# A change to a kernel

A Trainium2 kernel in raw Bass. Each change is traced through the code before it is run; then its result is given, and at the end why.

## The inputs

From the reference program:

~~~python
D_MODEL = 1024
BATCH = 1
SEQ = 512
DEPTH = 1
SSD_HEADS = 8
SSD_HEAD_DIM = 64
SSD_D = SSD_HEADS * SSD_HEAD_DIM
SSD_GROUPS = 2
SSD_STATE = 128
SSD_CONV = 4
SSD_CHUNK = 128
SSD_CONV_DIM = SSD_D + 2 * SSD_GROUPS * SSD_STATE
SSD_COLS = SSD_D + SSD_CONV_DIM + SSD_HEADS
RWKV_HEADS = 8
RWKV_HEAD_DIM = 64
RWKV_D = RWKV_HEADS * RWKV_HEAD_DIM
DECAY_LORA = 64
AAA_LORA = 64
GATE_LORA = 128
RWKV_COLS = 3 * RWKV_D + DECAY_LORA + AAA_LORA + GATE_LORA
RWKV_GN_EPS = 64e-5
D_MIX = SSD_D + RWKV_D
D_IN = SSD_COLS + RWKV_COLS
D_FF = 2816
FFN_CONV = 3
NORM_EPS = 1e-6
D_BRANCH = 512
N_BRANCHES = 3
EPS = 1e-6
GMLP_CHUNK = 128
GMLP_GROUPS = 4
GMLP_GDIM = D_BRANCH // GMLP_GROUPS
GLA_HEADS = 4
GLA_DK = D_BRANCH // 2 // GLA_HEADS
GLA_DV = D_BRANCH // GLA_HEADS
GLA_GATE_RANK = 16
GLA_GATE_TAU = 16.0
GLA_CHUNK = 64
DSA_HEADS = 4
DSA_HDIM = D_BRANCH // DSA_HEADS
DSA_IDX_HEADS = 4
DSA_IDX_DIM = 64
DSA_QBLOCK = 128
DSA_TOPK_MAX = 256
N_BUCKETS = 32
N_GROUPS = 4
def setup_inputs(seed=0):
    out = dict(first_inputs(seed))
    for name, value in second_inputs(seed + 1).items():
        if name != "x":
            out[name + "_2"] = value
    return out
def setup_inputs(seed=0):
    import zlib
    import numpy as np
    out = dict(_drawn_inputs(seed))
    spreads = {}
    factors = {'ssd_conv_b': 2.832,
     'rwkv_w2': 8.0,
     'rwkv_a0': 3.484,
     'rwkv_k_k': 3.451,
     'rwkv_ln_w': 3.072,
     'rwkv_ln_b': 6.892,
     'ffn_conv_b': 3.131,
     'b_mod_2': 4.463,
     'g_norm1_2': 3.131,
     'g_norm2_2': 3.572,
     'gmlp_ln_g_2': 8.0,
     'gmlp_ln_b_2': 27.74,
     'gmlp_b_s_2': 7.537,
     'gla_w_gate2_2': 4.394,
     'gla_b_gate_2': 8.0,
     'gla_norm_g_2': 8.0,
     'dsa_qnorm_g_2': 8.0,
     'dsa_knorm_g_2': 8.0,
     'rel_bias_2': 7.124,
     'b_branch_gate_2': 8.0,
     'b_group_2': 33.08,
     'b_router_2': 37.333}
    for name, (base, spread) in spreads.items():
        noise = np.random.default_rng([zlib.crc32(name.encode()), seed]).standard_normal(out[name].shape)
        drawn = base * np.exp(spread * noise) if base else spread * noise
        out[name] = __import__('jax').numpy.asarray(drawn.astype(out[name].dtype))
    for name, factor in factors.items():
        out[name] = (out[name] * factor).astype(out[name].dtype)
    return out
~~~

## The kernel

This version passes the check below. Parts that the changes do not touch are left out, as marked.

~~~python
from contextlib import ExitStack
import numpy as np
import concourse.bass as bass
from concourse import mybir
F32 = mybir.dt.float32
F32R = mybir.dt.float32r
I32 = mybir.dt.int32
ALU = mybir.AluOpType
ACT = mybir.ActivationFunctionType
AX = mybir.AxisListType
T = 512
P = 128
NT = T // P
# ... lines 14 to 36 left out
XS, BM, CM, DT, WA, GL, RR, KK_, VV, ZZ, N_PROJ = 0, 4, 6, 8, 9, 10, 11, 15, 19, 23, 28
# ... lines 38 to 44 left out
CONSTS, N_CONST = layout(
    [("ident", P), ("ones", P), ("blk64", P), ("flip", P), ("strict64", P), ("incl64", P), ("incl128", P),
     ("level0t", P)] + [(f"level{k}", P) for k in range(7)] +
    [("carry64", T), ("carry128", T), ("sel16", NE * P), ("bucket", 2 * T), ("neg128", P)])
SMALL, N_SMALL = layout(
    [("g_pre_mix", KT), ("g_post_mix", KT), ("g_pre_ffn", KT), ("g_post_ffn", KT),
     ("conv_w", 4 * 8), ("conv_b", 8), ("dt_bias", 1), ("a_log", 1), ("d_skip", 4), ("ssd_norm", 4),
     ("mu", 14), ("w0", 4), ("a0", 4), ("k_k", 4), ("k_a", 4), ("r_k", 4), ("ln_w", 4), ("ln_b", 4),
# ... lines 53 to 60 left out
def build(nc, units, fixed, x, skew, out):
    ctx = ExitStack()
    with ctx:
# ... lines 64 to 76 left out
        def sem(name):
            if name not in sems:
                sems[name] = ctx.enter_context(nc.semaphore(name))
            return sems[name]
        def C(name, rows=P, a=0, b=None):
            o, w = CONSTS[name]
            return fix[0:rows, C0 + o + a:C0 + o + (w if b is None else b)]
        def S(name, j=0, n=1, rows=P):
            o, _ = SMALL[name]
            return fix[0:rows, S0 + o + j:S0 + o + j + n]
# ... lines 87 to 100 left out
        def bank_of(what, k=0):
            return place[what, k][0]
        def filled(eng, what, k=0, it=None):
            b, n, per = place[what, k]
            eng.wait_ge(full[b], n + 1 if it is None else it * per + (n + 1))
        def emptied(eng, what, k=0, it=None):
            b, n, per = place[what, k]
            eng.wait_ge(free[b], n + 1 if it is None else it * per + (n + 1))
        def freed(what, k=0):
# ... lines 110 to 113 left out
            def link(self, ins):
                self.n += 1
                ins.then_inc(self.sem, 1)
                self.eng.wait_ge(self.sem, self.n if self.it is None else self.it * self.per + self.n)
# ... lines 118 to 123 left out
        def part(name, off, cols, base=None):
            return nc.alloc_sbuf_tensor_at(name, [P, cols], F32R, offset=(arena_at if base is None else base) + 4 * off)
# ... lines 126 to 144 left out
        YM = N_PROJ * PADW
        WK = YM + 8 * T
        def proj(t, r0=0, r1=P, shift=0):
# ... lines 148 to 154 left out
        w_in1 = Weights("w_in1", WK + 4096)
# ... lines 156 to 176 left out
        k_strict, k_incl, k_level0t = [C(name, b=CH) for name in ("strict64", "incl64", "level0t")]
        k_ident, k_level0, k_level5 = [C(name, a=CH) for name in ("strict64", "incl64", "level0t")]
# ... lines 179 to 260 left out
        one_ka = small(4)
# ... lines 262 to 264 left out
        sel4 = small(1)
# ... lines 266 to 281 left out
        token = small(4).bitcast(I32)
# ... lines 283 to 298 left out
        def _(pe):
            chunk = [0]
            def mm(o, l, r, start=True, stop=True):
                return nc.tensor.matmul(o, l, r, start=start, stop=stop)
            def tr(o, i):
                k = i.shape[0]
                return nc.tensor.transpose(o, i, C("ident", k, 0, k))
# ... lines 306 to 313 left out
            def take(weights, it=None, per=0):
                q = chunk[0]
                chunk[0] += 1
                pe.wait_ge(sem("split_ready"), q + 1 if it is None else it * per + (q + 1))
                return weights.slot(q)
            def norm_sum(what, srcs, ones, ready, b=4):
                o = open_(what, 0, b)
                for k, src in enumerate(srcs):
                    pe.wait_ge(*ready(k))
                    last = mm(o, ones, src, k == 0, k == len(srcs) - 1)
                close(last, what)
            n_rs = [0]
            def token_sums(what, srcs, ready, b=4):
                o = open_(what, 0, b)
                for k, src in enumerate(srcs):
                    pe.wait_ge(*ready(k))
                    for j in range(4):
                        last = mm(o[32 * j:32 * j + 32, 0:P], C("ones", P, 0, 32), src[:, j * P:(j + 1) * P],
                                  k == 0, k == len(srcs) - 1)
                close(last, what)
            def spread_rs(what, b=4):
                n_rs[0] += 1
                pe.wait_ge(sem("rstd_ready"), n_rs[0])
                o = open_(("rs", what), 0, b)
                for j in range(4):
                    last = mm(o[:, j * P:(j + 1) * P], C("ident", P, 32 * j, 32 * j + 1).to_broadcast([P, P]), v_rs[:, 0:P])
                close(last, ("rs", what))
            def tile_of(w, nk, width, col, rhs, o, first, ready=None):
                hi, lo = [part_.rearrange("p (k c) -> p k c", k=nk) for part_ in w]
                c = slice(col, col + P)
                for k in range(nk):
                    if ready:
                        pe.wait_ge(sem(ready), k + 1)
                    begun = mm(o, hi[:, k, c], rhs.hi(k), k == 0, False)
                    if first and k == 0:
                        begun.then_inc(sem("split_used"), 1)
# ... lines 350 to 357 stand in the diff
                    t0 += 1
            def modulation(i):
                if i:
                    emptied(pe, "mod_rows", i - 1)
                    if i == 1:
                        pe.wait_ge(sem("sel_ready"), 1)
                    for j in range(2):
                        c = MOD_COLS + 2 * (i - 1) + j
                        last = mm(PSB[7][:, c:c + 1], mod_rows[:, j * P:(j + 1) * P], sel4[:, :])
                    if i == N_MOD1:
                        last.then_inc(sem("mod_ready"), 1)
                        return
                rows_of_unit(i, W_MOD_UNIT + i, 7)
            def rows_of_unit(i, u, b):
                pe.wait_ge(sem(f"weights{u % RING}_loaded"), 16 * (u // RING + 1))
                w = ring[:, u % RING, :].rearrange("p (k c) -> p k c", k=KT)
                o = open_("mod_rows", i, b)
                for r in range(2):
                    for j in range(4):
                        k = 2 * j + r
                        last = mm(o[32 * j:32 * j + 32, 0:256], csil[:, k:k + 1].to_broadcast([P, 32]), w[:, k, :],
                                  r == 0, r == 1)
                close(last, "mod_rows", i)
            def last_rows(g, j):
                rows_of_unit(N_MOD1 + 2 * g + j, W_MOD2_UNITS[g] + j, 5 + j)
            def last_columns(g):
                o = open_("mod_columns", g, 7)
                for j in range(2):
                    emptied(pe, "mod_rows", N_MOD1 + 2 * g + j)
                    for c in range(2):
                        last = mm(o[:, 2 * j + c:2 * j + c + 1], mod_rows2[g][j][:, c * P:(c + 1) * P], sel4[:, :])
                close(last, "mod_columns", g)
            pe.wait_ge(sem("ident_loaded"), 16)
            pe.wait_ge(sem("x_loaded"), 16 * NT)
            for k in range(KT):
                o = open_("x", k, k % 4)
                for t in range(NT):
                    last = tr(o[:, t * P:(t + 1) * P], A(XT + t * D + k * P, P))
# ... lines 396 to 408 stand in the diff
                o = open_("xs_tm", t, t)
                for k in range(4):
                    last = tr(o[:, k * P:(k + 1) * P], proj(XS + k)[:, t * P:(t + 1) * P])
                close(last, "xs_tm", t)
            def prepare(m, step, b):
                c = slice(m * P, (m + 1) * P)
                if step == 1:
                    pe.wait_ge(sem("tanh_ready"), 1)
                    close(mm(open_("a_low", m, b), M("wa2", CH, P)[:, c], proj(WA, CH, P)), "a_low", m)
                if step == 2:
                    close(mm(open_("w_low", m, b), M("wa2", 0, CH)[:, c], A(TW, T, 0, CH)), "w_low", m)
                if step == 3:
                    pe.wait_ge(sem("sq_kk"), m + 1)
                    o = open_("kk_sums", m, b)
                    for t in range(NT):
                        last = mm(o[:, 2 * t:2 * t + 2], pr_P[:, t * P:(t + 1) * P], C("blk64")[:, 0::CH])
                    close(last, "kk_sums", m)
                if step == 4:
                    norm_sum(f"sum_bonus{m}", [pr_INV], C("blk64"), lambda _: (sem("bonus_in"), m + 1), b)
                if step == 5:
                    pe.wait_ge(sem("kk_rs_ready"), m + 1)
                    o = open_("kk_rs", m, b)
                    for t in range(NT):
                        for e in range(2):
                            last = mm(o[rows_of(e), t * P:(t + 1) * P], kk_rs[:, 2 * t + e:2 * t + e + 1].to_broadcast([P, CH]),
                                      C("ident"))
                    close(last, "kk_rs", m)
            prepare(0, 1, 4)
            for i in range(2):
                o = open_("b_tm", i, 5 + i)
                for t in range(2):
                    for g in range(2):
                        last = tr(o[:, (t * 2 + g) * P:(t * 2 + g + 1) * P],
# ... lines 442 to 459 left out
            def cs_row(h):
                close(mm(open_("cs_row", h, 5 + h % 2), C("sel16", 8, h * P, (h + 1) * P), ym(5, 0, 8)), "cs_row", h)
            o = open_("chunk_decay", 0, 7)
            for h in range(8):
                last = mm(o[:, h * NT:(h + 1) * NT], C("sel16", 8, h * P, (h + 1) * P), ym(5, 0, 8)[:, P - 1::P])
# ... lines 465 to 509 left out
            for m in range(4):
                pe.wait_ge(sem("pair_ready"), m + 1)
                o = open_("last_decay", m, 0)
                for e in range(2):
                    for i in range(2):
                        last = mm(o[rows_of(i), e * NT:(e + 1) * NT], C("ident")[:, rows_of(e)],
# ... lines 516 to 609 left out
                for e in range(2):
                    for i in range(2):
                        mm(c8(o)[rows_of(i), 4 * e:4 * e + 4, :], C("ident")[:, rows_of(e)], chunks(proj(RR + m), i), True, False)
# ... lines 613 to 640 left out
            def sum_y(m):
                emptied(pe, ("rwkv_y", 0), m)
                norm_sum(f"sum_y{m}", [ew(m)], C("blk64"),
                         lambda _: (freed(("rwkv_y", 1), m), place[("rwkv_y", 1), m][1] + 1), 4 + m % 2)
            for m in range(4):
# ... lines 646 to 650 left out
                for t in range(NT):
                    for i in range(2):
                        q, cn = rows_of(i), 2 * t + i
                        for e in range(2):
                            b = 4 * e + t
                            last = mm(c8(o[i])[rows_of(e), t, :], C("ident")[q, q], c8(proj(KK_ + m))[q, b, :], True, cn == 0)
# ... lines 657 to 668 left out
            for m in range(4):
                pe.wait_ge(sem("sq_y"), m + 1)
                for t in range(NT):
                    c = 2 * (m * NT + t)
                    last = mm(o[:, c:c + 2], proj(VV + m)[:, t * P:(t + 1) * P], C("blk64")[:, 0::CH])
            close(last, "head_squares")
            pe.wait_ge(sem("head_rs_ready"), 1)
            for m in range(4):
                o = open_("y_rs", m, m)
                for t in range(NT):
                    for e in range(2):
                        c = 2 * (m * NT + t) + e
                        last = mm(o[e * CH:(e + 1) * CH, t * P:(t + 1) * P],
                                  head_rs[:, c:c + 1].to_broadcast([P, CH]), C("ident"))
# ... lines 683 to 686 left out
            project("mix", 4, w_out1, y1, ready="y_ready")
            def sums(what, names, ready):
                token_sums(what, names, lambda k: (sem(ready), k + 1))
# ... lines 690 to 696 left out
            def up(kind, phase, sub, it=None, ready=None):
                for i in range(4):
# ... lines 699 to 701 left out
                    close(tile_of(w, KT, P, 0, in_ff, o, True, None if i else ready), kind + "_up", k)
# ... lines 703 to 711 left out
            def gated(kind, n):
# ... lines 713 to 720 left out
                chunk[0] += 12 * (times - 1)
# ... lines 722 to 725 left out
            up("ffn", "first", 0, ready="ffn_in_ready")
# ... lines 727 to 732 left out
            for i in range(2):
                close(mm(open_("bias_row", i, 6 + i)[0:4, :], S("rel_bias", 0, 4), C("bucket", P, i * T, (i + 1) * T)),
# ... lines 735 to 738 left out
            project("p2", 1, w_in2, in2, MISC, ready="h_ready")
# ... lines 740 to 742 left out
            project("p2", 4, w_in2, in2)
# ... lines 744 to 748 left out
            project("p2", 3, w_in2, in2, 8)
            norm_sum("gmlp_mean", [p2(AV + k) for k in range(4)], C("ones"), lambda k: (free[bank_of("p2", AV + k)], place["p2", AV + k][1] + 1))
            project("p2", 2, w_in2, in2, 14)
            sums("gmlp_var", [A(g_SQ + k * T) for k in range(4)], "sq_gmlp")
            project("p2", 1, w_in2, in2, 18)
            spread_rs("gmlp_var")
            project("p2", 1, w_in2, in2, 22)
# ... lines 756 to 764 left out
            for g in range(4):
                o = open_("mixed", g, 4 + g)
                for t in range(NT):
                    c = slice(t * P, (t + 1) * P)
                    mm(o[:, c], A(g_VT, 2048)[:, t * T + g * P:t * T + (g + 1) * P], A(g_WS)[:, g * P:(g + 1) * P], True, False)
                    last = mm(o[:, c], C("ones"), M("b_s")[:, g * P:(g + 1) * P], False, True)
# ... lines 771 to 835 left out
            def spread(what, i, rs):
                o = open_(what, i, 4 + i % 4)
                for j in range(4):
                    last = mm(o[:, j * P:(j + 1) * P], C("ident", P, 32 * j + i, 32 * j + i + 1).to_broadcast([P, P]), rs)
# ... lines 840 to 887 left out
            def logits(hh, t):
# ... lines 889 to 893 left out
                close(mm(o[:, 0:n], C("flip"), A(d_HK[hh] + 384 - t * P, n), False, True), ("logits", hh), t)
# ... lines 895 to 930 left out
            def statistics(k):
# ... lines 932 to 934 left out
                return mm(o_route[32:64, :], C("ones")[:, 0:32], A(SQ2 + k * T), k == 0, k == KT - 1)
# ... lines 936 to 960 left out
            mm(o[:, 0:16], C("incl128"), hot16, True, False)
            mm(o[:, 0:16], C("ones"), pre[:, 0:16], False, True)
            close(mm(o[:, 16:20], C("ones"), pre[:, 16:20]), "rank")
            for i in range(2):
                emptied(pe, "mod_columns", i)
                o = open_("gt2_row", i, 6 + i)
                for k in range(4):
                    last = mm(o[:, k * P:(k + 1) * P], mod[:, 40 + 4 * i + k:41 + 4 * i + k].to_broadcast([P, P]), C("ident"))
# ... lines 969 to 1029 left out
        def _(act):
# ... lines 1031 to 1036 left out
                f(v_rs[:, 0:P], v_tmp[:, 0:P], ACT.Sqrt).then_inc(sem("rstd_ready"), 1)
            n_x, n_hi = [0], [0]
            def squares_of_x(dst, name, term=None):
                for k in range(KT):
                    if term:
                        emptied(act, term, k)
                    else:
                        act.wait_ge(sem("x_updated"), n_x[0] + k + 1)
                    f(dst(k), res[:, k, :], ACT.Square).then_inc(sem(name), 1)
                n_x[0] += 0 if term else KT
            def round_hi(tiles, what, shift=None):
                for k in range(KT):
                    if k < KT - 1:
                        act.wait_ge(sem("scaled"), n_hi[0] + k + 1)
                    else:
                        emptied(act, ("rs", what))
                    if shift is None:
                        f(tiles.hi(k), tiles.raw(k), ACT.Copy).then_inc(sem("hi_rounded"), 1)
                    else:
                        f(tiles.hi(k), tiles.raw(k), ACT.Identity, bias=shift(k)).then_inc(sem("hi_rounded"), 1)
                n_hi[0] += KT - 1
            def evac(what, k, o, i=None, func=ACT.Copy, **kw):
                filled(act, what, k)
                f(o, PSB[bank_of(what, k)] if i is None else i, func, **kw).then_inc(freed(what, k), 1)
            act.dma_start(fix[:, 0:2 * P], fixed[:, 0:2 * P]).then_inc(sem("ident_loaded"), 16)
            act.dma_start(fix[:, S0:M0], fixed[:, S0:M0]).then_inc(sem("params_loaded"), 16)
            act.wait_ge(sem("x_loaded"), 16 * NT)
            act.dma_start(fix[:, 2 * P:S0], fixed[:, 2 * P:S0]).then_inc(sem("fixed_loaded"), 16)
            act.dma_start(fix[:, M0:N_FIX], fixed[:, M0:N_FIX]).then_inc(sem("fixed_loaded"), 16)
            for k in range(KT):
                evac("x", k, res[:, k, :])
            rstd()
            act.wait_ge(sem("params_loaded"), 16)
# ... lines 1070 to 1076 stand in the diff
                    f(proj(XS + t - 10), proj(XS + t - 10), ACT.Silu).then_inc(sem("xbc_ready"), 1)
                if t == 18:
                    f(expA[:, :], S("a_log"), ACT.Exp).then_inc(sem("exp_a_ready"), 1)
                    act.wait_ge(sem("dt_abs_ready"), 1)
                    f(ym(4, 0, 8), ym(3, 0, 8), ACT.Exp, scale=-1.0).then_inc(sem("dt_exp_ready"), 1)
                if t == 20:
                    act.wait_ge(sem("to_end_ready"), 1)
                    f(ym(3, 0, 8), ym(3, 0, 8), ACT.Exp).then_inc(sem("to_end_exp_ready"), 1)
            act.wait_ge(sem("mixed"), 2)
            f(A(TW, T, 0, CH), proj(WA, 0, CH), ACT.Tanh).then_inc(sem("tanh_ready"), 1)
            f(proj(GL), proj(GL), ACT.Sigmoid).then_inc(sem("sigmoid_ready"), 1)
            def prepare(m, step):
                if step == 1:
                    if m == 0:
                        act.wait_ge(sem("mixed"), 14)
                    f(pr_P, proj(KK_ + m), ACT.Square, scale=S("k_k", m)).then_inc(sem("sq_kk"), 1)
                    f(pr_KK, proj(KK_ + m), ACT.Copy, scale=S("k_k", m)).then_inc(sem("kk_scaled"), 1)
                    evac("a_low", m, pr_B, None, ACT.Sigmoid, bias=S("a0", m))
                    emptied(act, "a_low", m)
                    f(pr_INV, pr_B, ACT.Identity, scale=S("k_a", m), bias=one_ka[:, m:m + 1]).then_inc(sem("ka_ready"), 1)
                if step == 2:
                    evac("w_low", m, pr_W, None, ACT.Sigmoid, bias=S("w0", m))
                if step == 4:
                    act.wait_ge(sem("kk_inverted"), m + 1)
                    f(kk_rs, kk_rs, ACT.Sqrt).then_inc(sem("kk_rs_ready"), 1)
                if step == 5:
                    act.wait_ge(sem("log_sums_ready"), m + 1)
                    filled(act, f"sum_bonus{m}")
                    f(pr_INV, pr_P, ACT.Exp, scale=EXP_HALF).then_inc(sem("exp_pair"), 1)
                    f(pr_P, pr_P, ACT.Exp, scale=-EXP_HALF).then_inc(sem("exp_pair"), 1)
            prepare(0, 1)
            for i in range(2):
                evac("b_tm", i, A(s_BT + i * T))
# ... lines 1110 to 1273 left out
            def gate(n, m):
# ... lines 1275 to 1282 left out
                evac(("gates", n), m, sig[n][m % b], None, ACT.Sigmoid, bias=S("b_branch", n * KT + m))
# ... lines 1284 to 1353 left out
        def _(dve):
# ... lines 1355 to 1360 left out
            def ts(o, a, s1, s2=None, op0=ALU.mult, op1=None):
                return V.tensor_scalar(o, a, s1, s2, op0) if op1 is None else V.tensor_scalar(o, a, s1, s2, op0, op1)
# ... lines 1363 to 1375 left out
            def scaled_parts(tiles, what, rs, gain, ready, shift=None):
                for k in range(KT + 2):
                    if k < KT:
                        stt(tiles.raw(k), res[:, k, :], gain(k), rs, ALU.mult, ALU.mult)\
                            .then_inc(sem("scaled") if k < KT - 1 else freed(("rs", what)), 1)
                    if k >= 2:
                        j = k - 2
                        dve.wait_ge(sem("hi_rounded"), n_hi[0] + j + 1)
                        raw, hi = tiles.raw(j), tiles.hi(j).bitcast(F32)
                        if shift is None:
                            tt(tiles.lo(j), raw, hi, ALU.subtract).then_inc(sem(ready), 1)
                        else:
                            stt(tiles.lo(j), raw, shift(j), hi, ALU.add, ALU.subtract).then_inc(sem(ready), 1)
                n_hi[0] += KT
            def split(tiles, k, ready):
                link(V.tensor_copy(tiles.hi(k), tiles.raw(k)))
                tt(tiles.lo(k), tiles.raw(k), tiles.hi(k).bitcast(F32), ALU.subtract).then_inc(sem(ready), 1)
            def log1p(o, u, t1, t2):
                link(ts(t1, u, 2.0, None, ALU.add))
                link(V.reciprocal(t1, t1))
                link(tt(t1, t1, u, ALU.mult))
                link(tt(t2, t1, t1, ALU.mult))
                link(ts(o, t2, 1.0 / (2 * LOG1P_TERMS + 1)))
                for i in range(LOG1P_TERMS - 1, 0, -1):
                    link(stt(o, o, 1.0 / (2 * i + 1), t2, ALU.add, ALU.mult))
                link(stt(o, o, 1.0, t1, ALU.add, ALU.mult))
            for k in range(KT):
                emptied(dve, "x", k)
                tt(A(SQ + k * T), res[:, k, :], res[:, k, :], ALU.mult).then_inc(sem("sq_pre_mix"), 1)
            pv = A(PROJ, N_PROJ * PADW).rearrange("p (t c) -> p t c", c=PADW)
            V.memset(pv[:, :, 0:3], 0.0).then_inc(sem("pads_zeroed"), 1)
            dve.wait_ge(sem("params_loaded"), 16)
            rs = rstd("sum_pre_mix", 1.0 / D, 1e-6)
            scaled_parts(in1, "sum_pre_mix", rs, lambda k: S("g_pre_mix", k), "xn_ready")
            dve.wait_ge(sem("fixed_loaded"), 32)
# ... lines 1411 to 1416 stand in the diff
                link(ts(buf, proj(t), S("conv_w", 3 * 8 + t), S("conv_b", t), ALU.mult, ALU.add))
                link(stt(buf, proj(t, shift=1), S("conv_w", 2 * 8 + t), buf, ALU.mult, ALU.add))
                link(stt(buf, proj(t, shift=2), S("conv_w", 1 * 8 + t), buf, ALU.mult, ALU.add))
                link(stt(buf, proj(t, shift=3), S("conv_w", t), buf, ALU.mult, ALU.add))
                V.tensor_copy(proj(t), buf).then_inc(sem("conv_ready"), 1)
            dt, cs, de, t3, t4, t5, t6, t7 = [ym(i, 0, 8) for i in (0, 5, 2, 3, 4, 1, 6, 7)]
            emptied(dve, "proj", DT)
            link(ts(dt, proj(DT, 0, 8), S("dt_bias", rows=8), None, ALU.add))
            link(ts(t3, dt, -1.0))
            tt(t3, t3, dt, ALU.max).then_inc(sem("dt_abs_ready"), 1)
            for i, t in enumerate([WA, GL] + list(range(RR, RR + 12))):
                emptied(dve, "proj", t)
                buf = A(CONV + 2 * T + (i % 2) * T)
                link(tt(buf, proj(t, shift=1), proj(t), ALU.subtract))
                stt(proj(t), buf, S("mu", i), proj(t), ALU.mult, ALU.add).then_inc(sem("mixed"), 1)
                if i == 5:
                    dve.wait_ge(sem("dt_exp_ready"), 1)
                    log1p(t5, t4, t6, t7)
                    link(ts(dt, dt, 0.0, None, ALU.max))
                    link(stt(dt, t5, 2.0, dt, ALU.mult, ALU.add))
                    link(ts(t6, dt, expA[0:8, :], -1.0, ALU.mult, ALU.mult))
                    link(V.tensor_tensor_scan(cs, C("carry128", 8), t6, 0.0, ALU.mult, ALU.add))
                    last = four(cs)[:, :, P - 1:P].to_broadcast([8, NT, P])
                    tt(four(t3), last, four(cs), ALU.subtract).then_inc(sem("to_end_ready"), 1)
                if i == 8:
                    dve.wait_ge(sem("to_end_exp_ready"), 1)
                    tt(de, t3, dt, ALU.mult).then_inc(sem("dt_ready"), 1)
            def prepare(m, step):
                kt, rt, vt = proj(KK_ + m), proj(RR + m), proj(VV + m)
                if step == 2:
                    dve.wait_ge(sem("ka_ready"), m + 1)
                    link(tt(kt, kt, pr_INV, ALU.mult))
                    stt(pr_INV, rt, S("r_k", m), kt, ALU.mult, ALU.mult).then_inc(sem("bonus_in"), 1)
                if step == 3:
                    filled(dve, "kk_sums", m)
                    ts(kk_rs, PSB[bank_of("kk_sums", m)][:, 0:8], 1e-24, None, ALU.max).then_inc(freed("kk_sums", m), 1)
                    emptied(dve, "kk_sums", m)
                    V.reciprocal(kk_rs, kk_rs).then_inc(sem("kk_inverted"), 1)
                if step == 7 or m and step == 3:
                    emptied(dve, "w_low", m)
                    V.tensor_tensor_scan(pr_P, C("carry64"), pr_W, 0.0, ALU.mult, ALU.add).then_inc(sem("log_sums_ready"), 1)
                if step == 4:
                    filled(dve, f"sum_bonus{m}")
                    tt(ym(4 + m), vt, PSB[bank_of(f"sum_bonus{m}")], ALU.mult).then_inc(freed(f"sum_bonus{m}"), 1)
                if step == 5:
                    filled(dve, "kk_rs", m)
                    dve.wait_ge(sem("kk_scaled"), m + 1)
                    tt(pr_KK, pr_KK, PSB[bank_of("kk_rs", m)], ALU.mult).then_inc(freed("kk_rs", m), 1)
                    emptied(dve, "kk_rs", m)
                    link(tt(pr_B, pr_B, pr_KK, ALU.mult))
# ... lines 1467 to 1474 stand in the diff
            d3 = dec3[:, :].rearrange("p (i t h) -> p i t h", i=3, t=NT)
            def per_head(i, t):
                return d3[:, i, t, :].unsqueeze(2).to_broadcast([P, 8, CH])
            for t in range(NT):
                filled(dve, "xs_tm", t)
                src = PSB[bank_of("xs_tm", t)].rearrange("p (h c) -> p h c", h=8)
                tt(A(s_XS2 + t * T).rearrange("p (h c) -> p h c", h=8), src, per_head(2, t), ALU.mult)\
                    .then_inc(sem("xs2_ready"), 1)
                tt(A(s_XD + t * T).rearrange("p (h c) -> p h c", h=8), src, per_head(0, t), ALU.mult)\
                    .then_inc(freed("xs_tm", t), 1)
            for g in range(2):
                filled(dve, "scores", g)
                tt(four(A(s_GT + g * T)), four(PSB[bank_of("scores", g)]), rep4(C("incl128")), ALU.mult)\
                    .then_inc(freed("scores", g), 1)
            prepare(0, 3)
            emptied(dve, "chunk_decay")
            cl = c_last[:, :].rearrange("p (h t) -> p h t", h=8)
            for t in range(3):
                filled(dve, "state", t)
                o = A(s_SI + t * T)
                if t == 0:
                    V.tensor_copy(o, PSB[bank_of("state", t)]).then_inc(freed("state", t), 1)
                else:
                    v8 = lambda a: a.rearrange("p (h c) -> p h c", h=8)
                    emptied(dve, "state", t - 1)
                    link(tt(v8(o), v8(A(s_SI + (t - 1) * T)), cl[:, :, t:t + 1].to_broadcast([P, 8, CH]), ALU.mult))
                    tt(o, o, PSB[bank_of("state", t)], ALU.add).then_inc(freed("state", t), 1)
            emptied(dve, "state", 2)
            def head_free(h):
                if h % 2 == 0:
                    dve.wait_ge(sem("ssd_head_used"), h // 2 + 1)
                else:
                    filled(dve, "ssd_y", h // 2)
            def log_decays(h):
# ... lines 1509 to 1512 left out
                for t in range(NT):
                    c = slice(t * P, (t + 1) * P)
                    last = ts(A(s_HB + (h % 4) * T)[:, c], row[:, c], d3[:, 1, t, h:h + 1], 0.0, ALU.subtract, ALU.min)
                last.then_inc(freed("cs_row", h), 1)
            def gated(m):
                filled(dve, "ssd_y", m)
                emptied(dve, "proj", ZZ + m)
                stt(ym(m), proj(XS + m), S("d_skip", m), PSB[bank_of("ssd_y", m)], ALU.mult, ALU.add)\
# ... lines 1521 to 1528 left out
            def ssd_norm(g):
                rs = PSB[bank_of(("rs", f"sum_ssd{g}"))]
                filled(dve, ("rs", f"sum_ssd{g}"))
                for i in range(2):
                    m = 2 * g + i
                    stt(ym(m), ym(m), S("ssd_norm", m), rs, ALU.mult, ALU.mult)\
# ... lines 1535 to 1552 left out
            def begin_pair(m):
# ... lines 1554 to 1560 left out
                link(ts(ew(e_AT)[:, 0:T:CH], pr_KK[:, 0:T:CH], -1.0))
# ... lines 1562 to 1630 left out
            tt(mod[:, 0:40], PSB[7][:, MOD_COLS:MOD_COLS + 40], S("b_mod", 0, 40), ALU.add).then_inc(sem("mod_added"), 1)
            dve.wait_ge(sem("mod_added"), 1)
            link(stt(gm2, mod[:, 32:40], 1.0, S("g2", 0, KT), ALU.add, ALU.mult))
# ... lines 1634 to 1641 left out
            ts(head_rs, PSB[bank_of("head_squares")][:, 0:32], 1.0 / CH, 64e-5, ALU.mult, ALU.add).then_inc(freed("head_squares"), 1)
            emptied(dve, "head_squares")
            V.reciprocal(head_rs, head_rs).then_inc(sem("head_inverted"), 1)
            for m in range(4):
                y = ew(m)
                filled(dve, "y_rs", m)
                stt(y, y, S("ln_w", m), PSB[bank_of("y_rs", m)], ALU.mult, ALU.mult).then_inc(freed("y_rs", m), 1)
                emptied(dve, "y_rs", m)
                emptied(dve, f"sum_bonus{m}")
                link(stt(y, y, S("ln_b", m), ym(4 + m), ALU.add, ALU.add))
# ... lines 1652 to 1659 left out
            def add_normed(src, gain, what, rs):
                for k in range(KT + 1):
                    if k < KT:
                        stt(src(k), src(k), S(gain, k), rs, ALU.mult, ALU.mult)\
# ... lines 1664 to 1680 left out
            def last_mod(g):
                c = slice(40 + 4 * g, 44 + 4 * g)
                filled(dve, "mod_columns", g)
                tt(mod[:, c], PSB[7][:, 0:4], S("b_mod", 40 + 4 * g, 4), ALU.add).then_inc(freed("mod_columns", g), 1)
            rs = rstd("sum_pre_ffn", 1.0 / D, 1e-6)
            scaled_parts(in_ff, "sum_pre_ffn", rs, lambda k: S("g_pre_ffn", k), "ffn_in_ready")
            def conv_gate(j, phase, sub, it=None):
# ... lines 1688 to 1693 left out
                for i in range(4):
                    emptied(dve, "ffn_up", (phase, sub, i), it)
                    u, c = lambda s_: A(F_UB + i * PADW + 3 - s_), A(F_CB + i * T)
                    link(ts(c, u(0), tap(i, 2), tap(i, 3), ALU.mult, ALU.add))
# ... lines 1698 to 1731 left out
            link(stt(gmod[:, :], mod[:, 8:8 + KT], 1.0, S("g1", 0, KT), ALU.add, ALU.mult))
# ... lines 1733 to 1737 left out
            for m in range(2):
                filled(dve, "forget", m)
                ts(bt[m], PSB[bank_of("forget", m)], S("b_gate", m), None, ALU.add).then_inc(freed("forget", m), 1)
                emptied(dve, "forget", m)
                link(ts(et[m], bt[m], -1.0))
                tt(et[m], et[m], bt[m], ALU.min).then_inc(sem("forget_abs"), 1)
            for m in range(2):
                dve.wait_ge(sem("forget_exp"), m + 1)
                log1p(qk[0], et[m], qk[1], A(l_AT))
                link(ts(bt[m], bt[m], -1.0, 0.0, ALU.mult, ALU.max))
                link(stt(bt[m], qk[0], 2.0, bt[m], ALU.mult, ALU.add))
                link(ts(et[m], bt[m], -1.0 / 16))
                link(V.tensor_tensor_scan(bt[m], C("carry128"), et[m], 0.0, ALU.mult, ALU.add))
            last_mod(1)
            filled(dve, "w_s")
            tt(four(A(g_WS)), four(PSB[bank_of("w_s")]), rep4(C("incl128")), ALU.mult).then_inc(freed("w_s"), 1)
# ... lines 1754 to 1763 left out
            for k in range(4):
                v = p2(AV + k)
                last = stt(v, v, S("gmlp_g", k), rs, ALU.mult, ALU.mult)
# ... lines 1767 to 1771 left out
                ts(v, v, S("gmlp_b", k), None, ALU.add).then_inc(sem("gmlp_v_ready"), 1)
            for m in range(2):
                emptied(dve, "p2", GQ + m)
                ts(p2(GQ + m), p2(GQ + m), 0.125).then_inc(sem("level_ready"), 1)
            dve.wait_ge(sem("level_ready"), 2)
            def merge_level(lv):
                mask = C("ident" if lv == 0 else f"level{lv - 1}").bitcast(mybir.dt.int32)
# ... lines 1779 to 1812 left out
            def invert_rows(what, rs):
                filled(dve, what)
                ts(rs, PSB[bank_of(what)][:, 0:P], 1.0 / P, 1e-6, ALU.mult, ALU.add).then_inc(freed(what), 1)
# ... lines 1816 to 1840 left out
            link(ts(qg[:, :], S("q_g"), float(P) ** -0.5))
            for i in range(8):
                t = p2(DQ + i)
                filled(dve, "qk_rs", i)
                stt(t, t, qg[:, :] if i < 4 else S("k_g"), PSB[bank_of("qk_rs", i)], ALU.mult, ALU.mult)\
                    .then_inc(freed("qk_rs", i), 1)
            for hh in range(4):
# ... lines 1848 to 1850 left out
                stt(o, o, S("gla_g"), PSB[bank_of("gla_rs", hh)], ALU.mult, ALU.mult)\
# ... lines 1852 to 1871 left out
            link(V.tensor_copy(ma[0], C("neg128")))
            emptied(dve, "iw")
            for t in range(1, NT):
                n = (t + 1) * P
                for hh in range(4):
# ... lines 1877 to 1879 left out
                    if hh == 0:
                        ts(sc[t], r_, w_).then_inc(sem("relu_used"), 1)
# ... lines 1882 to 1884 left out
                link(tt(sc[t][:, t * P:n], sc[t][:, t * P:n], C("neg128"), ALU.add))
# ... lines 1886 to 1896 left out
            for t in range(1, NT):
                dve.wait_ge(topk, 6 * 15 + 3 + t)
                link(ts(ma[t], sc[t], -3e38, -1e30, ALU.is_gt, ALU.mult))
            def masked(i):
# ... lines 1901 to 1908 left out
                V.tensor_reduce(nmax[:, i % 4:i % 4 + 1], lg, AX.X, ALU.max, negate=True).then_inc(sem("logits_ready"), 1)
# ... lines 1910 to 1914 left out
            for i in range(16):
# ... lines 1916 to 1921 left out
                ts(lg, lg, rinv[:, t:t + 1]).then_inc(sem("probs_ready"), 1)
# ... lines 1923 to 1935 left out
            for k in range(KT):
                last = ts(g_route[:, k, 0:20], M("w_route")[:, k * 20:(k + 1) * 20], gm2[:, k:k + 1])
            last.then_inc(sem("g_route_ready"), 1)
            filled(dve, "c_route")
            tt(c_route, PSB[bank_of("c_route")][:, 0:20], S("b_route", 0, 20), ALU.add).then_inc(freed("c_route"), 1)
# ... lines 1941 to 1948 left out
            link(V.tensor_copy(x_rows[:, :, D + 4:D + 5].bitcast(I32), token.unsqueeze(2)))
# ... lines 1950 to 1953 left out
            link(ts(rs4.unsqueeze(2), rows[:, :, 32:33], 1.0 / D, 1e-6, ALU.mult, ALU.add))
# ... lines 1955 to 1965 left out
            def first_of(hot, below):
                link(stt(hot, below, 0.0, first, ALU.is_equal, ALU.mult))
                link(V.tensor_reduce(none, hot, AX.X, ALU.max))
                link(tt(hot, hot, each(none), ALU.is_equal))
            link(V.tensor_reduce(mx, lg[:, :, 0:4], AX.X, ALU.max))
# ... lines 1971 to 1973 left out
            link(V.tensor_reduce(none, oh, AX.X, ALU.max))
# ... lines 1975 to 1985 left out
            link(V.tensor_reduce(sel, rt_p.rearrange("p (t g c) -> p t c g", t=NT, g=4), AX.X, ALU.add))
            link(V.tensor_reduce(v1, sel, AX.X, ALU.max))
# ... lines 1988 to 1990 left out
            link(V.tensor_reduce(v2, sel, AX.X, ALU.max))
# ... lines 1992 to 2001 left out
            link(ts(ov, count, 128.0, None, ALU.is_gt))
# ... lines 2003 to 2008 left out
            link(ts(delta, delta, 384.0, None, ALU.add))
# ... lines 2010 to 2013 left out
            link(V.tensor_reduce(rank, grid, AX.X, ALU.add))
            for t in range(NT):
                ts(hot[t], slot_ids, rank[:, t:t + 1], rs4[:, t:t + 1], ALU.is_equal, ALU.mult).then_inc(sem("hot_ready"), 1)
            link(V.tensor_copy(slot, rank))
            dve.wait_ge(sem("route_exp"), 1)
            link(V.tensor_reduce(pg, rt_e.rearrange("p (t c) -> p t c", t=NT), AX.X, ALU.add))
            dve.wait_ge(sem("route_exp"), 2)
            link(ts(w1, ev, 1.0, None, ALU.add))
# ... lines 2022 to 2033 left out
            def scale_of(b):
                dve.wait_ge(sem(f"rows{b % 3}_loaded"), 16 * (b // 3 + 1))
                ts(x_scale[b % 2], C("ident"), xb[b % 3][:, D + 5:D + 6]).then_inc(sem("scale_ready"), 1)
            def split_rows(b):
                for i in range(2):
                    filled(dve, "rows", 2 * b + i)
                    for k in range(4 * i, 4 * i + 4):
                        last = ts(xt_raw[xt_of(b)][:, k * P:(k + 1) * P], PSB[4 + i][:, k % 4 * P:(k % 4 + 1) * P],
# ... lines 2042 to 2058 left out
                    else:
                        last.then_inc(sem("rows_out"), 1)
            expert_lo(0)
            split_rows(0)
            g3 = gid_m.rearrange("p (j c) -> p j c", c=3)
            link(tt(g3, oc[:, 1:4].unsqueeze(1).to_broadcast([P, 3, 3]), jc.unsqueeze(2).to_broadcast([P, 3, 3]), ALU.is_le))
            link(V.tensor_reduce(gid, g3, AX.X, ALU.add))
            link(ts(gid_f[:, 0:3], gid, 12.0))
            link(stt(gid_f[:, 3:6], gid, 0.0, gid_f[:, 0:3], ALU.is_equal, ALU.add))
            link(ts(gid_f[:, 6:9], gid, 3.0, -2.0, ALU.is_equal, ALU.mult))
            link(tt(gid_f[:, 6:9], gid_f[:, 6:9], gid_f[:, 0:3], ALU.add))
            V.tensor_copy(gid_i, gid_f).then_inc(sem("groups_ready"), 1)
            expert_lo(1)
            dve.wait_ge(sem("rows0_loaded"), 16)
            for s in range(NX):
                b, i = s // 4, s % 4
                filled(dve, "expert_up", s)
                dve.wait_ge(sem("expert_silu"), s + 1)
                stt(e_act[s % 2], PSB[bank_of("expert_up", s)][:, 256:512], xb[b % 3][:, D + i:D + i + 1], e_sg[s % 2],
                    ALU.mult, ALU.mult).then_inc(freed("expert_up", s), 1)
                if s + 2 < NX:
                    expert_lo(s + 2)
                if i == 0 and b:
                    add_rows(b - 1)
                if i == 0 and b + 1 < NB:
                    scale_of(b + 1)
                if i == 2 and b + 1 < NB:
                    split_rows(b + 1)
            add_rows(NB - 1)
        @block.gpsimd
        def _(pool):
            ch = Chain(pool, "pool_step")
            unit, chunk = [0], [0]
# ... lines 2092 to 2101 stand in the diff
                    hi, lo = weights.slot(q + c)
                    if it is not None:
                        pool.sem_inc(sem("chunk_waited"), 1)
# ... lines 2105 to 2111 stand in the diff
                with pool.Fori(0, times) as it:
                    ch.enter(it, 4)
                    split_unit(weights, 1, it)
# ... lines 2115 to 2128 stand in the diff
            filled(pool, "mix", KT - 1)
            split_units(w_ff, 3 * NF, 2)
            filled(pool, "ffn_down", ("last", 0, KT - 1))
            split_units(w_in2, 18, 2)
            filled(pool, "p2", 35)
            split_units(w_br[0], 2 * 6)
            filled(pool, "dsa_y", 3)
            split_units(w_br[2], 6 + 4)
            filled(pool, "mix2", KT - 1)
            nc.gpsimd.iota(slot_ids_i, [[1, P]], base=0, channel_multiplier=0).then_inc(sem("slot_ids_made"), 1)
            pool.wait_ge(sem("slots_ready"), 1)
            for j in range(8):
                emptied(pool, "x_rows", j)
            pool.wait_ge(sem("slots_emptied"), 16 * NB)
            for t in range(NT):
                nc.gpsimd.indirect_dma_start(slots[:, :], bass.IndirectOffsetOnAxis(ap=slot[:, t:t + 1], axis=0),
                                             x_rows[:, t, :], None).then_inc(sem("rows_placed"), 16)
            for b in range(NB):
                pool.wait_ge(sem("rows_out"), b + 1)
                nc.gpsimd.indirect_dma_start(
                    out[:, :], bass.IndirectOffsetOnAxis(ap=xb[b % 3][:, D + 4:D + 5].bitcast(I32), axis=0),
                    xb[b % 3][:, 0:D], None, bounds_check=T - 1, oob_is_err=False).then_inc(sem(f"out{b % 3}_stored"), 16)
            for i in range(3):
                pool.wait_ge(sem(f"out{i}_stored"), 16 * ((NB - i + 2) // 3))
        @block.sync
        def _(sp):
            for t in range(NT):
                sp.dma_start(A(XT + t * D, D), x[t * P:(t + 1) * P, :]).then_inc(sem("x_loaded"), 16)
            for u in range(RING):
                sp.dma_start(ring[:, u, :], units[u, :, :]).then_inc(sem(f"weights{u}_loaded"), 16)
            end1 = W_MOD_UNIT + N_MOD1
            mods = dict([(W_MOD_UNIT + i, i) for i in range(N_MOD1)] +
                        [(W_MOD2_UNITS[g] + j, N_MOD1 + 2 * g + j) for g in range(2) for j in range(2)])
# ... lines 2162 to 2171 left out
            def load_unit(u):
# ... lines 2173 to 2175 left out
                else:
                    sp.wait_ge(sem("split_ready"), halves_split(before))
                sp.dma_start(ring[:, u % RING, :], units[place_of(u), :, :]).then_inc(sem(f"weights{u % RING}_loaded"), 16)
            def stream(first, end):
                times = (end - first) // RING
                with sp.Fori(0, times) as i:
                    for j in range(RING):
                        u = first + j
                        sp.wait_ge(sem("split_ready"), i * (2 * RING) + halves_split(u - RING))
                        sp.dma_start(ring[:, u % RING, :],
                                     units[bass.ds(RING * i + place_of(u), 1), :, :].rearrange("a p n -> (a p) n"))\
                            .then_inc(sem(f"weights{u % RING}_loaded"), 16)
# ... lines 2188 to 2257 left out
def _constants():
    f = np.float32
    s, t = np.arange(P)[:, None], np.arange(P)[None, :]
    out = {"ident": s == t, "ones": np.ones((P, P)), "blk64": s // CH == t // CH, "flip": s + t == P - 1,
# ... lines 2262 to 2277 left out
def _prepare(i):
# ... lines 2279 to 2312 left out
    small = {
# ... lines 2314 to 2317 left out
        "k_a": i["rwkv_k_a"], "r_k": i["rwkv_r_k"], "ln_w": i["rwkv_ln_w"], "ln_b": i["rwkv_ln_b"],
# ... lines 2319 to 2348 left out
~~~

## The check

Each version is built for the chip and then run in the instruction-level simulator with its race detector on. The run must end, and the outputs must be finite and agree with the reference within bounds. A version can fail by a data race, a semaphore race, a deadlock, NaN or inf, wrong values, a read of memory that it has not written, or a refusal by the build. The simulator fills memory that was never written with NaN and refuses most reads of bytes that still belong to an earlier tile.

## Change 1, to the kernel above

~~~diff
--- before.py
+++ after.py
@@ -350,8 +350,8 @@
                     mm(o, lo[:, k, c], rhs.hi(k), False, False)
                     last = mm(o, hi[:, k, c], rhs.lo(k), False, k == nk - 1)
                 return last
-            def project(what, n_units, weights, rhs, t0=0, b0=0, nb=4, ready=None):
-                for i in range(2 * n_units):
+            def project(what, n_units, weights, rhs, t0=0, b0=0, nb=4, ready=None, left_out=0):
+                for i in range(2 * n_units - left_out):
                     w = take(weights)
                     o = open_(what, t0, b0 + t0 % nb)
                     close(tile_of(w, KT, P, 0, rhs, o, True, None if i else ready), what, t0)
@@ -396,13 +396,16 @@
                 close(last, "x", k)
             token_sums("sum_pre_mix", [A(SQ + k * T) for k in range(KT)], lambda k: (sem("sq_pre_mix"), k + 1))
             spread_rs("sum_pre_mix")
-            project("proj", 14, w_in1, in1, ready="xn_ready")
+            project("proj", 14, w_in1, in1, ready="xn_ready", left_out=1)
+            chunk[0] += 1
             pe.wait_ge(sem("fixed_loaded"), 32)
             pe.wait_ge(sem("dt_ready"), 1)
             o = open_("dec3", 0, 4)
             for i in range(3):
                 for t in range(NT):
                     last = tr(o[:, (i * NT + t) * 8:(i * NT + t + 1) * 8], ym([0, 5, 2][i], 0, 8)[:, t * P:(t + 1) * P])
+                    if i == 0 and t == 0:
+                        last.then_inc(sem("split_used"), 1)
             close(last, "dec3")
             pe.wait_ge(sem("xbc_ready"), 8)
             for t in range(NT):
@@ -1070,7 +1073,7 @@
             round_hi(in1, "sum_pre_mix")
             f(csil[:, :], S("c", 0, KT), ACT.Silu).then_inc(sem("csil_ready"), 1)
             act.wait_ge(sem("pads_zeroed"), 1)
-            for t in range(N_PROJ):
+            for t in range(N_PROJ - 1):
                 evac("proj", t, proj(t), None, ACT.Silu if ZZ <= t < ZZ + 4 else ACT.Copy)
                 if 10 <= t < 18:
                     act.wait_ge(sem("conv_ready"), t - 9)
@@ -1411,6 +1414,8 @@
             for name, o in [("strict64", k_strict), ("incl64", k_incl), ("level0t", k_level0t), ("ident", k_ident)] + \
                     [(f"level{i}", k_level[i]) for i in range(6)]:
                 link(tt(o, C(name, b=CH), C(name, a=CH), ALU.add))
+            V.tensor_reduce(sel4[:, :], C("ident")[:, 0::32], AX.X, ALU.add).then_inc(sem("sel_ready"), 1)
+            link(ts(one_ka[:, :], S("k_a", 0, 4), -1.0, 1.0, ALU.mult, ALU.add))
             for t in range(8):
                 emptied(dve, "proj", t)
                 buf = A(CONV + (t % 2) * T)
@@ -1467,8 +1472,6 @@
                 if step == 6:
                     dve.wait_ge(sem("exp_pair"), 2 * m + 2)
                     link(tt(rt, rt, pr_P, ALU.mult))
-            V.tensor_reduce(sel4[:, :], C("ident")[:, 0::32], AX.X, ALU.add).then_inc(sem("sel_ready"), 1)
-            link(ts(one_ka[:, :], S("k_a", 0, 4), -1.0, 1.0, ALU.mult, ALU.add))
             filled(dve, "dec3")
             V.tensor_copy(dec3[:, :], PSB[bank_of("dec3")][:, 0:96]).then_inc(freed("dec3"), 1)
             emptied(dve, "dec3")
@@ -2092,10 +2095,10 @@
             def unit_loaded(u, it=None, per=0):
                 v = 16 * (u // RING + 1)
                 pool.wait_ge(sem(f"weights{u % RING}_loaded"), v if it is None else it * (16 * per // RING) + v)
-            def split_unit(weights, i, it=None):
+            def split_unit(weights, i, it=None, halves=2):
                 u, q = unit[0] + i, chunk[0] + 2 * i
                 unit_loaded(u, it, 2)
-                for c in range(2):
+                for c in range(halves):
                     if i:
                         pool.wait_ge(sem("split_used"), q + c if it is None else it * 4 + (q + c))
                     raw = ring[:, u % RING, c * CHUNK:(c + 1) * CHUNK]
@@ -2105,7 +2108,7 @@
                     first = nc.gpsimd.tensor_scalar(hi, raw, 1.0, 1.0, ALU.mult, ALU.mult)
                     ch.link(first)
                     nc.gpsimd.tensor_tensor(lo, raw, hi.bitcast(F32), ALU.subtract).then_inc(sem("split_ready"), 1)
-            def split_units(weights, n, between=0):
+            def split_units(weights, n, between=0, last=2):
                 split_unit(weights, 0)
                 unit[0] += between
                 times = (n - 1) // 2
@@ -2115,14 +2118,15 @@
                     split_unit(weights, 2, it)
                 ch.leave(times)
                 if n % 2 == 0:
-                    split_unit(weights, n - 1)
+                    split_unit(weights, n - 1, None, last)
                 unit[0] += n
                 chunk[0] += 2 * n
             nc.gpsimd.iota(token, [[P, NT]], base=0, channel_multiplier=1)
             nc.gpsimd.iota(ids_i[:, 0:4], [[P, 4]], base=0, channel_multiplier=0).then_inc(sem("ids_ready"), 1)
             nc.gpsimd.iota(ids_i[:, 4:7], [[1, 3]], base=0, channel_multiplier=0).then_inc(sem("ids_ready"), 1)
             nc.gpsimd.iota(ids_i[:, 7:11], [[-1, 4]], base=4, channel_multiplier=0).then_inc(sem("ids_ready"), 1)
-            split_units(w_in1, 14)
+            split_units(w_in1, 14, last=1)
+            pool.sem_inc(sem("split_ready"), 1)
             unit[0] += N_MOD1
             filled(pool, "ry_w", 3)
             split_units(w_out1, 4)
~~~

### Trace

1. Hunks in order.
- `project` gains `left_out`: loop count, `take`, `open_`, PSUM banks.
- The "proj" call makes 27 trips, then does `chunk[0] += 1`; the first "dec3" transpose increments `split_used`.
- The ACT evacuation loop makes `N_PROJ - 1` = 27 trips.
- DVE: the `sel4` reduce (`sel_ready`) and the `one_ka` link move ahead of the convolution loop.
- `split_unit` gains `halves`: count of splits, `split_ready`, `split_used` waits.
- `split_units` gains `last`, used only by the tail unit when n is even.
- Pool: `split_units(w_in1, 14, last=1)`, then `pool.sem_inc(sem("split_ready"), 1)`.

2. Is tile 27 needed? Offsets are XS 0, BM 4, CM 6, DT 8, WA 9, GL 10, RR 11, KK_ 15, VV 19, ZZ 23. In the printed lines ZZ uses `ZZ + m` for m in 0..3, so tiles 23 to 26. Columns agree: SSD_D + SSD_CONV_DIM = 1536 is 12 tiles, the 8 DT columns take one tile, and RWKV_COLS = 1792 is 14 tiles, 27 in all. Tile 27 is padding. The printed readers (DVE t = 0..7, DT, WA, GL, RR to RR+11, ZZ+m) never name it. Whether a left-out line does cannot be told. The question closes on `emptied(dve, "proj", ZZ + m)`, whose largest index is 26.

3. PE and ACT counts. `range(2 * n_units - left_out)` is 27 trips, t = 0..26, and ACT evacuates t = 0..26. Bank use is t % 4, with the last on bank 2; bank 3's last tile is 23. The dropped pair is one `open_`/`close` and its one `evac`, so neither side waits for a partner that is gone. ACT's side work at t = 18 and t = 20 lies inside the shorter loop. How `place` is filled is left out; the printed `filled` and `emptied` read their numbers from it.

4. Chunk numbers. Pool's `split_units` ends with `chunk[0] += 2 * n` = 28. PE takes q = 0..26, then `chunk[0] += 1` gives 28. The first "mix" take is q = 28 on both sides and waits `split_ready` >= 29. The slot index therefore agrees.

5. Pool trips for w_in1. Unit 0 splits halves 0 and 1 with no `split_used` wait. `times = (14 - 1) // 2` = 6 covers units 1 to 12, halves 2 to 25. First trip: i = 1, q = 2, waits `split_used` >= 2 and 3. Middle trip, it = 3: 14 and 15 for i = 1. The tail is `split_unit(weights, 13, None, 1)`: q = 26, c = 0 only, waiting `split_used` >= 26. PE has begun chunks 0..25 by then, so no cycle arises. Real splits total 27.

6. `split_used` replacement. PE gives 27 increments from chunk starts, and the "dec3" transpose with i = 0, t = 0 gives the 28th. The next Pool wait after w_in1 is in `split_units(w_out1, 4)`, i = 1: q = 30, needing 28 + 2. Chunks 28 and 29 supply the 2. Could the 28th come out of turn? The Trainium skill's TensorE page states that MATMULs start and complete in program order, and a transpose is a MATMUL with `transpose_mode`, so it follows chunk 26. `close(last, "dec3")` acts on the i = 2, t = 3 transpose, a different instruction from the one given the new increment. This side closes.

7. Does PE's `dt_ready` wait now deadlock? `dt_ready` comes from DVE at i == 8, tile RR + 6 = 17, far below 26. ACT reaches t = 20 before it waits for `to_end_ready`, which DVE gives at i == 5. No dependency on tile 27 exists. Closed.

8. Hoisted DVE lines. `sel4` reads `C("ident")[:, 0::32]` and `one_ka` reads `S("k_a", 0, 4)`. DVE has passed `dve.wait_ge(sem("params_loaded"), 16)` and `dve.wait_ge(sem("fixed_loaded"), 32)`. The identity's own DMA is the earlier one on `ident_loaded`; DVE's ordering with it comes through PE, whose transposes wait `ident_loaded` before DVE passes `emptied(dve, "x", k)`. The outputs are small tiles of their own. ACT reads `one_ka` after `act.wait_ge(sem("mixed"), 14)`, an increment DVE issues after the linked write. PE reads `sel4` after `sel_ready` >= 1. `link` waits for its own `ts`, and `sel_ready` sits on the reduce itself. Closed.

9. `split_ready` and SP. SP waits `halves_split(before)`, whose body is left out; a whole unit is two halves, so unit 13 would give 28. 28 needs all 27 tensor_tensor increments plus the `sem_inc`, whichever of the last two lands first. The skipped second half of unit 13 has no reader on Pool. The ring reload is safe under that count.

10. `split_ready` and PE. Can the value 27 be reached without half 26? The last instructions on Pool are `ch.link(first)`, which waits for the `tensor_scalar` writing hi; then `nc.gpsimd.tensor_tensor(lo, raw, hi.bitcast(F32), ALU.subtract).then_inc(sem("split_ready"), 1)`, after which nothing waits; then `pool.sem_inc(sem("split_ready"), 1)`. `ch.leave(times)` precedes the tail unit, and `filled(pool, "ry_w", 3)` follows the increment. Neither orders it after the subtraction.

11. The Trainium skill's PSUM page says semaphore ops run on the sequencer, which waits only for prior instructions to be dispatched, so an increment of that kind is not a completion signal. The subtraction is attached to its own increment and may still be running. Values: half 25 done gives 26; `sem_inc` lands, giving 27; the subtraction of half 26 completes later, giving 28.

12. Who waits for 27? `take` for q = 26 does `pe.wait_ge(sem("split_ready"), q + 1 ...)` = 27. Before the change only half 26's own subtraction could make 27. Now either increment can. PE may then read `lo[:, k, c]` of chunk 26 (tile ZZ + 3) while Pool is writing it. Is there a rescue in `tile_of`? `hi` is safe through the link, but the second `mm` at k = 0 reads `lo` right away, with no further wait on Pool.

13. Is PE late enough to hide it? The tail split waits `split_used` >= 26, given by the first matmul of chunk 25. PE still has the rest of chunk 25 to run, and timing may cover the subtraction. No semaphore orders it, so a detector judging by order sees the wait met by two unordered increments even if the values come out right. The existing `pool.sem_inc(sem("chunk_waited"), 1)` is a different case: it adds to another semaphore, one that no printed `then_inc` touches.

14. Weighing. Counts, indices and hoisted lines hold. The one fault is the bare increment on `split_ready`, present on every schedule as a missing order. It would be met first as a semaphore race at PE's wait for 27; the unordered read of `lo` behind it is a possible data race. The remaining doubt is whether the simulator lets a Pool `sem_inc` pass a running Pool instruction. The forecast is a semaphore race.

Verdict before the run: it fails with a semaphore race (chance of passing: 30 in 100).

### Result

The version failed with a semaphore race.

~~~text
SemaphoreRace: PE (I-861) waits for semaphore $120 split_ready >= 27, which can be met by Pool (I-13632) (incremented it to 27) and also by Pool (I-13633) (incremented it to 28): on hardware the wait may pass after either.
~~~

## Trying a fix

Steps 10 to 12 found this. I-13632 is the subtraction of half 26, I-13633 the bare `pool.sem_inc(sem("split_ready"), 1)`, and PE's I-861 the `take` of chunk 26, waiting for 27. The repair tried here is to order the bare increment after the subtraction's own.

~~~diff
--- before.py
+++ after.py
@@ -2127,4 +2127,5 @@
             nc.gpsimd.iota(ids_i[:, 7:11], [[-1, 4]], base=4, channel_multiplier=0).then_inc(sem("ids_ready"), 1)
             split_units(w_in1, 14, last=1)
+            pool.wait_ge(sem("split_ready"), chunk[0] - 1)
             pool.sem_inc(sem("split_ready"), 1)
             unit[0] += N_MOD1
~~~

After `split_units(w_in1, 14, last=1)` `chunk[0]` is 28, so Pool waits for 27, which only the 27 real subtractions can supply. The bare increment then follows everything PE's wait for 27 counts and still makes 28. No cycle arises: half 26 needs only `split_used` >= 26. The remaining risk is a left-out reader of tile 27, or a left-out line that relied on its evacuation; the printed lines show neither. Chance of passing: 86 in 100.

The patched version passed the check.

The run confirms that ordering the bare increment behind the subtraction is enough for the check, and with it the change as a whole; the patched version was not run on a chip. The patch cures the fault and gives up only Pool running on past its last subtraction. "half 26 needs only `split_used` >= 26" is false: `split_unit` also calls `unit_loaded(u, it, 2)`. The hoisted lines were not tested alone.

## Why change 1 failed

The message states the rule: a wait for a count must not be open to two increments without an order. An increment is safe when it comes after the wait, or after the increments that the wait counted.

In the passing kernel the 28th increment came from chunk 27's split. That waited for `split_used` >= 27, which PE gives at chunk 26's first matmul, after its own wait for 27.

A chip could be harmed: PE could pass and read chunk 26's `lo` half-written. Timing may hide it; not run.

The trace in hindsight. The forecast was right, by the real cause. Steps 10 to 12 decided it, and they hold.

Recounted: 27 trips, 6 loop trips, tail wait `split_used` >= 26, and q = 28 for the first "mix" take all hold. Step 6 leaves out the second wait of the unit at q = 30, which is for 31; chunk 30 supplies it. Its "The next Pool wait after w_in1" is true of waits on `split_used` only: `filled(pool, "ry_w", 3)` is an earlier Pool wait.

The message settles step 14's doubt, at least for the checker: it does not take Pool order as ordering the two increments. The possible data race on `lo` is removed in the patched version by the same wait. Steps 2, 3 and 9 leaned partly on left-out lines, and said so except for the word "safe" in step 9 and for "The question closes" in step 2, which the printed lines alone do not support.

To carry over. When a skipped piece of work is replaced by a bare semaphore increment to keep a count, check each consumer's wait for a lower count of that semaphore. The bare increment must be ordered after that wait, or after the increments that the wait counts; waiting first for the last real increment, as the patch does, is one way to get this.
